# A change to a kernel

A Trainium2 kernel in Tile for eight cores. Each change is traced through the code before it is run; then its result is given, and at the end why.

## The inputs

From the reference program:

~~~python
D_MODEL = 1024
BATCH = 1
SEQ = 4096
DEPTH = 1
MEM_LEN = 256
EPS = 1e-6
LRU_WIDTH = D_MODEL
LRU_HEADS = 8
LRU_HEAD_DIM = LRU_WIDTH // LRU_HEADS
CONV_WIDTH = 4
LRU_C = 8.0
GLA_HEADS = 4
GLA_DV = D_MODEL // 8
GLA_DK = GLA_DV // 2
GLA_V_WIDTH = GLA_HEADS * GLA_DV
GLA_K_WIDTH = GLA_HEADS * GLA_DK
GLA_RANK = 16
GLA_TAU = 16.0
GLA_CHUNK = 64
XA_HEADS = 4
XA_HEAD_DIM = D_MODEL // 8
XA_WIDTH = XA_HEADS * XA_HEAD_DIM
MIX_WIDTH = LRU_WIDTH + GLA_V_WIDTH + XA_WIDTH
IN_SIZES = (LRU_WIDTH, GLA_K_WIDTH, GLA_K_WIDTH, GLA_V_WIDTH, GLA_RANK, XA_WIDTH, MIX_WIDTH)
IN_WIDTH = LRU_WIDTH + 2 * GLA_K_WIDTH + GLA_V_WIDTH + GLA_RANK + XA_WIDTH + MIX_WIDTH
kernel_name = "hybrid_rglru_gla_memxattn_parallel_heads"
_first_inputs = setup_float32
_narrow_inputs = setup_float32
~~~

The reference program's inputs, by name, type and shape, before any split over the cores:

~~~text
x: bfloat16 [1, 4096, 1024]
mem: bfloat16 [1, 256, 1024]
norm_g: bfloat16 [1, 1024]
mem_norm_g: bfloat16 [1, 1024]
w_in: bfloat16 [1, 1024, 4624]
conv_w: bfloat16 [1, 4, 1024]
conv_b: bfloat16 [1, 1024]
lru_w_a: bfloat16 [1, 8, 128, 128]
lru_b_a: bfloat16 [1, 8, 128]
lru_w_i: bfloat16 [1, 8, 128, 128]
lru_b_i: bfloat16 [1, 8, 128]
lru_lambda: bfloat16 [1, 1024]
gla_w_g2: bfloat16 [1, 16, 256]
gla_b_g: bfloat16 [1, 256]
gla_norm_g: bfloat16 [1, 512]
w_mem_kv: bfloat16 [1, 1024, 1024]
w_out: bfloat16 [1, 2048, 1024]
final_norm_g: bfloat16 [1024]
~~~

## The kernel

This version passes the check below. Parts that the changes do not touch are left out, as marked.

~~~python
import contextlib
import numpy as np
import concourse.bass as bass
from concourse import mybir
from concourse.libnrt import PhysicalAddress, get_dma_mask_from_physical, logical_to_physical_core_id
ACT = mybir.ActivationFunctionType
ALU = mybir.AluOpType
AX = mybir.AxisListType
F32 = mybir.dt.float32
F32R = mybir.dt.float32r
BF16 = mybir.dt.bfloat16
F16 = mybir.dt.float16
U8 = mybir.dt.uint8
ALL = ("core_a", "core_b", "hbm")
GROUPS = [list(range(8))]
T = 512
NB = 4
EPS = 1e-6
def input_shard_spec():
    return {"x": (None, ALL, None), "w_mem_kv": (None, None, ALL)}
def _tables():
    import ml_dtypes
    ident = np.eye(128, dtype=np.float32)
    j = np.arange(128)[:, None]
    i = np.arange(128)[None, :]
    cm = np.tile((j <= i).astype(np.uint8)[:, None, :], (1, 4, 1)).reshape(128, 512)
    sm = np.ones((128, 512), np.float32)
    sm[:, ::128] = 0.0
    rk = np.zeros((8, 128, 88), np.float32)
    for p in range(8):
        rk[p, :, p] = 1.0
        if p > 0:
            rk[p, :, 8 + p - 1] = 1.0
        rk[p, :, 16:24] = (np.arange(8) < p)
        for r in range(8):
            for r2 in range(8):
                rk[p, :, 24 + r * 8 + r2] = 1.0 if r < r2 < p else 0.0
    return ident.astype(ml_dtypes.bfloat16), ident.astype(np.float16), cm, sm, rk
def kernel(tc, ins, outs):
    nc = tc.nc
    es = contextlib.ExitStack()
    with es:
        E = mybir.EngineType
        es.enter_context(tc.manual_schedule(engines={E.PE, E.Activation, E.DVE}))
        _body(tc, nc, es, ins, outs[0])
def _to_rank0(tc, cc, sems, dst, src, entry):
    for arm in tc.SwitchCoreId([mybir.EngineType.Pool], n=128):
        rank = arm.logical % 8
# ... lines 49 to 55 left out
        else:
            if entry:
                cc.wait_entry_barrier(synchronizes=[])
            inc = sum(bin(get_dma_mask_from_physical(g, group[0])).count("1") for g in group[1:])
            for n, sem in enumerate(sems):
                cc.wait_inc(sem, inc, acquire=[dst(n)[:, 1:8]])
def _body(tc, nc, es, ins, out):
    ident_d, identh_d, cm_d, sm_d, rk_d = [nc.inline_tensor(a, name=f"tab{i}") for i, a in enumerate(_tables())]
    cst = es.enter_context(tc.sbuf_pool(name="cst", bufs=1))
    ps = es.enter_context(tc.psum_pool(name="ps", bufs=1))
    wpool = es.enter_context(tc.sbuf_pool(name="wp", bufs=5))
    wk = es.enter_context(tc.sbuf_pool(name="wk", bufs=2))
    lru_cm = tc.sbuf_pool(name="lru", bufs=1)
    lru = lru_cm.__enter__()
    early_cm = tc.sbuf_pool(name="early", bufs=1)
    early = early_cm.__enter__()
    def pt(shape, dt, tag, name):
        return ps.tile(shape, dt, tag=tag, bufs=4, name=name)
    xs = wpool.tile([128, NB, 1024], BF16, tag="w", name="xs")
    xv = ins["x"][0].rearrange("(b p) d -> p b d", p=128)
    win = ins["w_in"][0].rearrange("(k p) n -> p k n", p=128)
    wu = [wpool.tile([128, 8, 512], BF16, tag="w", name="w0")]
    for piece in ("x0", "w0", "x1", "w1", "w2", "w3", "x2", "x3"):
        i = int(piece[1])
        if piece[0] == "x":
            nc.sync.dma_start(out=xs[:, i, :], in_=xv[:, i, :])
        else:
            nc.sync.dma_start(out=wu[0][:, 2 * i:2 * i + 2, :], in_=win[:, 2 * i:2 * i + 2, 0:512])
    eps_t = cst.tile([128, 1], F32, name="eps_t")
    nc.vector.memset(eps_t[:], EPS)
    warm = cst.tile([128, 1], F32, name="warm")
    nc.scalar.activation(warm[:], eps_t[:], ACT.Sqrt)
    ngr = cst.tile([8, 128], BF16, name="ngr")
    nc.scalar.dma_start(out=ngr[:], in_=ins["norm_g"][:].rearrange("o (k p) -> (o k) p", p=128))
    identh = cst.tile([128, 128], F16, name="identh")
    nc.scalar.dma_start(out=identh[:], in_=identh_d[:])
    ident = cst.tile([128, 128], BF16, name="ident")
    nc.scalar.dma_start(out=ident[:], in_=ident_d[:])
    wg2 = cst.tile([128, 256], BF16, name="wg2")
    nc.vector.memset(wg2[:], 0.0)
    def load_w(c0, n, parts=1):
        t = wpool.tile([128, 8, n], BF16, tag="w", name=f"w{c0}")
        s = n // parts
        for i in range(parts):
            nc.sync.dma_start(out=t[:, :, i * s:(i + 1) * s], in_=win[:, :, c0 + i * s:c0 + (i + 1) * s])
        return t
    memx = wpool.tile([128, 2, 1024], BF16, tag="w", name="memx")
    nc.sync.dma_start(out=memx[:], in_=ins["mem"][0].rearrange("(b p) d -> p b d", p=128))
    for i in range(4):
        nc.sync.dma_start(out=wg2[32 * i:32 * i + 16, :], in_=ins["gla_w_g2"][0])
    wu.append(load_w(512, 512))
    wa = cst.tile([128, 8, 128], BF16, name="wa")
    wi = cst.tile([128, 8, 128], BF16, name="wi")
    nc.sync.dma_start(out=wa[:], in_=ins["lru_w_a"][0].rearrange("h i j -> i h j"))
    nc.sync.dma_start(out=wi[:], in_=ins["lru_w_i"][0].rearrange("h i j -> i h j"))
    wkv = cst.tile([128, 8, 128], BF16, name="wkv")
    nc.sync.dma_start(out=wkv[:], in_=ins["w_mem_kv"][0].rearrange("(k p) n -> p k n", p=128))
    wgl = cst.tile([128, 8, 32], BF16, name="wgl")
    nc.gpsimd.memset(wgl[:], 0.0)
    prow = [cst.tile([48, 128], BF16, name=f"prow{i}") for i in range(2)]
    PO = {}
    r0 = 0
    def prm(name, ap, n):
        nonlocal r0
        nc.gpsimd.dma_start(out=prow[r0 // 48][r0 % 48:r0 % 48 + n, :], in_=ap)
        PO[name] = r0
        r0 += n
    prm("mg", ins["mem_norm_g"][:].rearrange("o (k p) -> (o k) p", p=128), 8)
    prm("cb", ins["conv_b"][:].rearrange("o (k p) -> (o k) p", p=128), 8)
    prm("cw", ins["conv_w"][0].rearrange("w (k p) -> (w k) p", p=128), 32)
    nc.gpsimd.dma_start(out=wgl[:, :, 0:16], in_=win[:, :, 2048:2064])
    prm("ba", ins["lru_b_a"][0], 8)
    prm("bi", ins["lru_b_i"][0], 8)
    prm("lam", ins["lru_lambda"][:].rearrange("o (k p) -> (o k) p", p=128), 8)
    prm("bg", ins["gla_b_g"][:].rearrange("o (k p) -> (o k) p", p=128), 2)
    prm("gn", ins["gla_norm_g"][:].rearrange("o (k p) -> (o k) p", p=128), 4)
    ka = cst.tile([128, 8, T], BF16, tag="ka", name="ka")
    kdz, att = ka[:, 0:4, :], ka[:, 4:8, :]
    nc.gpsimd.memset(kdz, 0.0)
    nc.gpsimd.memset(att, 0.0)
    sm = cst.tile([128, 512], F32, name="sm")
    nc.gpsimd.dma_start(out=sm[:], in_=sm_d[:])
    pid = nc.gpsimd.partition_id()
    rk = cst.tile([128, 88], F32, name="rk")
    nc.gpsimd.dma_start(out=rk[:], in_=rk_d[bass.ds(pid, 1), :, :].rearrange("o p f -> (o p) f"))
    cm = cst.tile([128, 512], U8, name="cm")
    nc.sync.dma_start(out=cm[:], in_=cm_d[:])
    wqk = load_w(1024, 512)
    wv = load_w(1536, 512)
    wgx = load_w(2064, 512)
    fng = cst.tile([128, 1024], BF16, name="fng")
    nc.sync.dma_start(out=fng[:], in_=ins["final_norm_g"][:].partition_broadcast(128))
    fnr = cst.tile([8, 128], BF16, name="fnr")
    nc.sync.dma_start(out=fnr[:], in_=ins["final_norm_g"][:].rearrange("(k p) -> k p", p=128))
    ones = cst.tile([128, 1], BF16, name="ones")
    nc.vector.memset(ones[:], 1.0)
    mhalf = cst.tile([128, 16], F32, name="mhalf")
    nc.vector.memset(mhalf[:], -0.5)
    sz = cst.tile([128, 4, 2, 128], BF16, name="sz")
    gam = cst.tile([128, 8], F32, name="gam")
    def rstd_of(ss, n):
        rs = wk.tile([128, 1], F32, tag="rs", bufs=4, name="rs")
        nc.scalar.activation(rs[:], ss, ACT.Sqrt, bias=eps_t[:], scale=1.0 / n)
        return rs
    def sumsq(src):
        junk = early.tile([128, 1024], BF16, tag="junk", bufs=1, name="junk")
        ss = wk.tile([128, 1], F32, tag="ss", bufs=4, name="ss")
        nc.scalar.activation(junk[:], src, ACT.Square, accum_out=ss[:])
        return rstd_of(ss[:], 1024)
    def scaled(src, rs):
        rr = wk.tile([128, 1], F32, tag="rr", bufs=8, name="rr")
        nc.vector.reciprocal(rr[:], rs[:])
        h = early.tile([128, 1024], F16, tag="h", bufs=2, name="h")
        nc.vector.tensor_scalar(h[:], src, rr[:], None, ALU.mult)
        return h
    def h_T(h):
        tp = pt([128, 8, 128], F16, "aux", "tp")
        for k in range(8):
            nc.tensor.transpose(tp[:, k, :], h[:, k * 128:(k + 1) * 128], identh[:])
        return tp
    def g_evac(tp, g, dst):
        g = g.unsqueeze(2).to_broadcast([128, 8, 128])
        nc.vector.tensor_tensor(dst, tp[:], g, ALU.mult)
    hT = cst.tile([128, 8, T], F16, tag="hT", name="hT")
    mT = early.tile([128, 8, 256], F16, name="mT")
    glr = cst.tile([128, T], BF16, name="glr")
    pu = [pt([128, T], F32, "mm", "pu") for _ in range(4)]
    def x_diag(rs):
        dg = early.tile([128, 128], F16, tag="dg", bufs=2, name="dg")
        rr = wk.tile([128, 1], F32, tag="rr", bufs=8, name="rr")
        nc.vector.reciprocal(rr[:], rs[:])
        nc.vector.tensor_scalar(dg[:], identh[:], rr[:], None, ALU.mult)
        return dg
    def x_T(b, dg):
        for hf in range(2):
            tp = pt([128, 4, 128], F32, "aux", "tp")
            for k in range(4):
                nc.tensor.matmul(tp[:, k, :], lhsT=xs[:, b, (4 * hf + k) * 128:(4 * hf + k + 1) * 128], rhs=dg[:], start=True, stop=True)
            tps[b, hf] = tp
    def x_evac(b, hfs=(0, 1)):
        for hf in hfs:
            g = gam[:, 4 * hf:4 * hf + 4].unsqueeze(2).to_broadcast([128, 4, 128])
            nc.vector.tensor_tensor(hT[:, 4 * hf:4 * hf + 4, b * 128:(b + 1) * 128], tps[b, hf][:], g, ALU.mult)
    def u_q(b, *ms, ks=range(8)):
        sl = slice(128 * b, 128 * b + 128)
        for m in ms:
            for k in ks:
                nc.tensor.matmul(pu[m][:, sl], lhsT=wu[0][:, k, m * 128:(m + 1) * 128], rhs=hT[:, k, sl],
                                 start=(k == 0), stop=(k == 7))
    par = cst.tile([128, 48], F32, name="par")
    srcs = [(xs[:, b, :], gam[:], hT[:, :, b * 128:(b + 1) * 128]) for b in range(NB)]
    srcs += [(memx[:, b, :], par[:, 0:8], mT[:, :, b * 128:(b + 1) * 128]) for b in range(2)]
    tps = {}
    wz = cst.tile([128, T], BF16, name="wz")
    nc.vector.memset(wz[:], 0.0)
    def warm_pe(n):
        for _ in range(n):
            nc.tensor.matmul(pu[3][:], lhsT=wz[:, 0:128], rhs=wz[:], start=True, stop=True)
    par2 = cst.tile([128, 30], F32, name="par2")
    def params(i, dst):
        n = dst.shape[1]
        pp = pt([128, n], F32, "aux", "pp")
        nc.tensor.matmul(pp[:], lhsT=prow[i][0:n, :], rhs=identh[0:n, 0:n], start=True, stop=True)
        nc.vector.tensor_copy(dst[:], pp[:])
    warm_pe(8)
    pn = pt([128, 8], F32, "aux", "pn")
    nc.tensor.matmul(pn[:], lhsT=ngr[:], rhs=identh[0:8, 0:8], start=True, stop=True)
    junkv = early.tile([128, 512], BF16, name="junkv")
    ssA = wk.tile([128, 1], F32, tag="ss", bufs=4, name="ssA")
    ssB = wk.tile([128, 1], F32, tag="ssB", bufs=1, name="ssB")
    junk0 = early.tile([128, 1024], BF16, tag="junk", bufs=1, name="junk")
    nc.scalar.activation(junk0[:, 0:512], xs[:, 0, 0:512], ACT.Square, accum_out=ssA[:])
    nc.vector.tensor_tensor_reduce(junkv[:], xs[:, 0, 512:1024], xs[:, 0, 512:1024], 1.0 / 1024, EPS, ALU.mult, ALU.add, ssB[:])
    rs0 = wk.tile([128, 1], F32, tag="rs", bufs=4, name="rs")
    nc.scalar.activation(rs0[:], ssA[:], ACT.Sqrt, bias=ssB[:], scale=1.0 / 1024)
    rrs = [rs0] + [sumsq(srcs[b][0]) for b in range(1, NB)]
    dg0 = x_diag(rs0)
    x_T(0, dg0)
    nc.vector.tensor_copy(gam[:], pn[:])
    x_evac(0)
    warm_pe(2)
    u4 = (0, 1, 2, 3)
    u_q(0, *u4, ks=range(0, 4))
    x_T(1, x_diag(rrs[1]))
    x_evac(1)
    u_q(0, *u4, ks=range(4, 6))
    u_q(0, *u4, ks=range(6, 8))
    u_q(1, *u4, ks=range(0, 6))
    x_T(2, x_diag(rrs[2]))
    x_evac(2)
    u_q(1, *u4, ks=range(6, 8))
    u_q(2, *u4, ks=range(0, 4))
    x_T(3, x_diag(rrs[3]))
    x_evac(3)
    u_q(2, *u4, ks=range(4, 8))
    params(0, par)
    for b in (4, 5):
        tps[b] = scaled(srcs[b][0], sumsq(srcs[b][0]))
    def col(name, k=0, n=1):
        i = PO[name] + k
        return par[:, i:i + n] if i < 48 else par2[:, i - 48:i - 48 + n]
    def proj(w, off, n=128, mid=None):
        p = pt([n, T], F32, "mm", "pmm")
        for k in range(8):
            if k == 6 and mid:
                mid()
            nc.tensor.matmul(p[:], lhsT=w[:, k, off:off + n], rhs=hT[:, k, :], start=(k == 0), stop=(k == 7))
        return p
    uT = lru.tile([128, 8, 3 + T], BF16, name="uT")
    mlt = uT[:, :, 3:]
    uc = lru.tile([128, 8, T], BF16, tag="uc", name="uc")
    aa = lru.tile([128, 8, T], F32, name="aa")
    bx = lru.tile([128, 8, T], BF16, name="bx")
    sumr = cst.tile([128, 8], F32, name="sumr")
    hs = cst.tile([128, 24], BF16, name="hs")
    tcv = {}
    def uevac(m, p):
        nc.scalar.copy(uT[:, m, 3:], p[:])
        nc.gpsimd.tensor_copy(hs[:, 3 * m:3 * m + 3], uT[:, m, T:T + 3])
        w0 = PO["cw"] + m
        t = lru.tile([128, T], BF16, tag="tcv", bufs=4, name="tcv")
        nc.gpsimd.tensor_scalar(t[:, 3:], uT[:, m, 3:T], par[:, w0:w0 + 1], col("cb", m), ALU.mult, ALU.add)
        tcv[m] = t
    def conv(*ms, kks=(1, 2, 3)):
        for kk in kks:
            for m in ms:
                w0 = PO["cw"] + m
                dst = uc[:, m, 3:] if kk == 3 else tcv[m][:, 3:]
                nc.vector.scalar_tensor_tensor(dst, uT[:, m, 3 + kk:kk + T], par[:, w0 + 8 * kk:w0 + 8 * kk + 1], tcv[m][:, 3:], ALU.mult, ALU.add)
    def gates(m):
        pr = pt([128, T], F32, "aux", "pr")
        nc.tensor.matmul(pr[:, 3:], lhsT=wa[:, m, :], rhs=uc[:, m, 3:], start=True, stop=True)
        pi = pt([128, T], F32, "aux", "pi")
        nc.tensor.matmul(pi[:, 3:], lhsT=wi[:, m, :], rhs=uc[:, m, 3:], start=True, stop=True)
        return pr, pi
    def tanhs(m, g):
        nc.scalar.activation(aa[:, m, 3:], g[0][:, 3:], ACT.Tanh, bias=hb[:, m:m + 1], scale=0.5, accum_out=sumr[:, m:m + 1])
        nc.scalar.activation(bx[:, m, 3:], g[1][:, 3:], ACT.Tanh, bias=hb[:, 8 + m:9 + m], scale=0.5)
    def bx0(m):
        nc.vector.scalar_tensor_tensor(bx[:, m, 3:], bx[:, m, 3:], 1.0, uc[:, m, 3:], ALU.add, ALU.mult)
    def exps(m):
        a2 = lru.tile([128, T], F32, tag="a2", bufs=2, name="a2")
        nc.scalar.activation(aa[:, m, 3:], aa[:, m, 3:], ACT.Exp, bias=cc1[:, m:m + 1], scale=cc1[:, m:m + 1])
        nc.gpsimd.tensor_tensor(a2[:, 3:], aa[:, m, 3:], aa[:, m, 3:], ALU.mult)
        nc.gpsimd.tensor_scalar(mlt[:, m, 3:], a2[:, 3:], -0.25, 0.25, ALU.mult, ALU.add)
    spl = lru.tile([128, 2, T], F32, tag="spl", name="spl")
    for m in range(4):
        u_q(3, m)
        uevac(m, pu[m])
    pg = pt([128, T], F32, "aux", "pg")
    for k in range(8):
        r = 32 * (k % 4)
        nc.tensor.matmul(pg[r:r + 32, :], lhsT=wgl[:, k, :], rhs=hT[:, k, :], start=(k < 4), stop=(k >= 4), tile_position=(0, r))
    nc.scalar.copy(glr[:], pg[:])
    conv(0, kks=(1,))
    params(1, par2)
    hb = cst.tile([128, 16], F32, name="hb")
    nc.vector.tensor_scalar(hb[:], col("ba", 0, 16), 0.5, None, ALU.mult)
    nbg = cst.tile([128, 2], F32, name="nbg")
    nc.vector.tensor_scalar(nbg[:], col("bg", 0, 2), -1.0, None, ALU.mult)
    conv(0, kks=(2, 3))
    conv(1)
    splam = cst.tile([128, 8], F32, name="splam")
    nc.scalar.activation(splam[:], col("lam", 0, 8), ACT.Softplus, scale=-1.0)
    cc1 = cst.tile([128, 8], F32, name="cc1")
    ccT = cst.tile([128, 8], F32, name="ccT")
    cum = cst.tile([128, 2, T], F32, name="cum")
    kva = cst.tile([128, 8, 256], F32R, tag="kva", name="kva")
    kvs = cst.tile([128, 256], F32R, name="kvs")
    G = {}
    def decays():
        for t in range(2):
            pl = pt([128, T], F32, "aux", "pl")
            nc.tensor.matmul(pl[:], lhsT=wg2[:, t * 128:(t + 1) * 128], rhs=glr[:], start=True, stop=True)
            nc.scalar.activation(spl[:, t, :], pl[:], ACT.Softplus, bias=nbg[:, t:t + 1], scale=-1.0)
    for m in range(4, 8):
        p = proj(wu[1], (m - 4) * 128, mid=decays if m == 4 else None)
        if m == 4:
            uevac(m, p)
            nc.scalar.activation(warm[:], eps_t[:], ACT.Tanh)
            conv(2, 3)
            nc.vector.tensor_scalar(cc1[:], splam[:], -4.0, None, ALU.mult)
            nc.vector.tensor_scalar(ccT[:], splam[:], -4.0 * T, None, ALU.mult)
            G[0] = gates(0)
            hts = [h_T(tps[b]) for b in (4, 5)]
            for b in (4, 5):
                g_evac(hts[b - 4], *srcs[b][1:])
            tanhs(0, G[0])
            continue
        uevac(m, p)
        if m == 7:
            kvp = pt([128, 256], F32, "aux", "kvp")
            for k in range(8):
                nc.tensor.matmul(kvp[:], lhsT=wkv[:, k, :], rhs=mT[:, k, :], start=(k == 0), stop=(k == 7))
            nc.scalar.copy(kvs[:], kvp[:])
        G[m - 4] = gates(m - 4)
        tanhs(m - 4, G[m - 4])
        if m % 2:
            conv(m - 1, m)
    exps(0)
    hr = cst.tile([128, 8, 24], BF16, name="hr")
    with tc.collective(replica_groups=GROUPS, shared_outs=[hr[:]], sems=1) as cc:
        inc = cc.remote_dma_broadcast_einops(hr[:], hs[:], remote_sem=cc.sems[0], repeat="R p f -> S p R f")
        cc.wait_inc(cc.sems[0], inc, acquire=[hr[:]])
    with tc.collective(replica_groups=GROUPS, shared_outs=[kva[:]], sems=1) as cc:
        inc = cc.remote_dma_broadcast_einops(kva[:], kvs[:], remote_sem=cc.sems[0], repeat="R p f -> S p R f")
        cc.wait_inc(cc.sems[0], inc, acquire=[kva[:]])
    for t in range(2):
        nc.vector.tensor_tensor_scan(cum[:, t, :], sm[:], spl[:, t, :], 0.0, ALU.mult, ALU.add)
    qs = lru.tile([128, 2, T], BF16, tag="qs", name="qs")
    ks = lru.tile([128, 2, T], BF16, tag="ks", name="ks")
    vs = cst.tile([128, 4, 512], BF16, name="vs")
    c4 = cum[:].rearrange("p t (c i) -> p t c i", i=128)
    dm = spl
    sdec = cst.tile([128, 3, 2, 4], F32, name="sdec")
    dml = wk.tile([128, 2, 4], F32, tag="dml", bufs=1, name="dml")
    eq = lru.tile([128, 2, T], BF16, tag="eq", name="eq")
    ek = lru.tile([128, 2, T], BF16, tag="ek", name="ek")
    ld = cst.tile([128, 2], F32, name="ld")
    qd = cst.tile([128, 2, T], BF16, name="qd")
    for i in range(4):
        p = proj(wqk, 128 * i)
        G[4 + i] = gates(4 + i)
        if i < 2:
            nc.vector.tensor_scalar(qs[:, i, :], p[:], 0.125, None, ALU.mult)
        else:
            nc.vector.tensor_copy(ks[:, i - 2, :], p[:])
        tanhs(4 + i, G[4 + i])
        exps(i + 1)
        if i == 0:
            nc.vector.tensor_tensor(dml[:], c4[:, :, :, 63], c4[:, :, :, 127], ALU.subtract)
            nc.vector.tensor_reduce(ld[:], c4[:, :, :, 127], AX.X, ALU.add)
            for t in range(2):
                nc.vector.tensor_tensor(dm[:, t, :].rearrange("p (c i) -> p c i", i=128), c4[:, t],
                                        c4[:, t, :, 63:64].to_broadcast([128, 4, 128]), ALU.subtract)
        if i == 1:
            nc.scalar.activation(sdec[:, 0], c4[:, :, :, 63], ACT.Exp, scale=-1.0 / 16)
            nc.scalar.activation(sdec[:, 1], dml[:], ACT.Exp, scale=1.0 / 16)
            nc.scalar.activation(sdec[:, 2], c4[:, :, :, 127], ACT.Exp, scale=-1.0 / 16)
        if i == 2:
            nc.scalar.activation(ek[:], dm[:], ACT.Exp, scale=1.0 / 16)
            nc.scalar.activation(eq[:], dm[:], ACT.Exp, scale=-1.0 / 16)
    def pv_tile(c):
        p = pt([128, T], F32, "mm", "pv")
        for k in range(8):
            nc.tensor.matmul(p[:], lhsT=hT[:, k, c * 128:(c + 1) * 128], rhs=wv[:, k, :], start=(k == 0), stop=(k == 7))
        nc.scalar.copy(vs[:, c, :], p[:])
    for t in range(2):
        for hh in range(2):
            sl = slice(64 * hh, 64 * hh + 64)
            nc.vector.tensor_tensor(kdz[sl, 2 * t + hh, :], ks[sl, t, :], ek[sl, t, :], ALU.mult)
    for t in range(2):
        nc.vector.tensor_tensor(qd[:, t, :], qs[:, t, :], eq[:, t, :], ALU.mult)
    pv_tile(0)
    exps(5)
    hsel = wk.tile([128, 24, 8], F32, tag="hsel", bufs=1, name="hsel")
    nc.vector.tensor_tensor(hsel[:], hr[:].rearrange("p r f -> p f r"),
                            rk[:, 8:16].unsqueeze(1).to_broadcast([128, 24, 8]), ALU.mult)
    halo = wk.tile([128, 24], F32, tag="halo", bufs=1, name="halo")
    nc.vector.tensor_reduce(halo[:], hsel[:], AX.X, ALU.add)
    nc.vector.tensor_copy(uT[:, :, 0:3], halo[:].rearrange("p (m c) -> p m c", c=3))
    ct = wk.tile([128, 2, 8, 3], F32, tag="ct", bufs=1, name="ct")
    def wcol(name, k=0, n=8):
        return col(name, k, n).unsqueeze(2).to_broadcast([128, n, 3])
    for kk in range(4):
        nc.vector.tensor_tensor(ct[:, 1], uT[:, :, kk:kk + 3], wcol("cw", 8 * kk), ALU.mult)
        nc.vector.tensor_tensor(ct[:, 0] if kk < 3 else uc[:, :, 0:3], ct[:, 1], wcol("cb") if kk == 0 else ct[:, 0], ALU.add)
    pv_tile(1)
    exps(6)
    pv_tile(2)
    exps(7)
    ph = pt([128, 2, 8, 3], F32, "aux", "ph")
    for m in range(8):
        nc.tensor.matmul(ph[:, 0, m, :], lhsT=wa[:, m, :], rhs=uc[:, m, 0:3], start=True, stop=True)
# ... lines 430 to 435 left out
    qx = cst.tile([128, 4, T], F32R, tag="qx", name="qx")
    def qx_tile(h):
        p = proj(wgx, h * 128)
        nc.scalar.copy(qx[:, h, :], p[:])
    krT = cst.tile([128, 2, 4, 128], BF16, name="krT")
# ... lines 441 to 450 left out
    ae = cst.tile([128, 8, 2], F32, name="ae")
    sr3 = wk.tile([128, 8], F32, tag="sr3", bufs=1, name="sr3")
    nc.vector.tensor_reduce(sr3[:], ct[:, 0], AX.X, ALU.add)
    nc.vector.tensor_tensor(sumr[:], sumr[:], sr3[:], ALU.add)
    apre = wk.tile([128, 8], F32, tag="apre", bufs=1, name="apre")
# ... lines 456 to 478 left out
    kv = cst.tile([128, 4, 2, 128], BF16, name="kv")
    st = cst.tile([128, 2, 128], F32, name="st")
    gs = cst.tile([128, 130], F32, name="gs")
    gr = cst.tile([128, 8, 130], F32, name="gr")
    ar = cst.tile([128, 9, 16], F32, name="ar")
    nc.gpsimd.memset(ar[:, 0, :], 0.0)
    def sqrt_m(m):
        nc.scalar.activation(mlt[:, m, 3:], mlt[:, m, 3:], ACT.Sqrt)
    def lscan(m):
        nc.vector.tensor_tensor(bx[:, m, :], bx[:, m, :], mlt[:, m, :], ALU.mult)
        hj = lru.tile([128, T], F32, tag="a2", bufs=2, name="hj")
        nc.vector.tensor_tensor_scan(hj[:], aa[:, m, :], bx[:, m, :], 0.0, ALU.mult, ALU.add)
        return hj
    def lscans(*ms):
        prev = None
        for m in ms:
            hj = lscan(m)
            if prev is not None:
                nc.vector.tensor_copy(ae[:, m - 1, 1:2], prev[:, T - 1:T])
            prev = hj
        nc.vector.tensor_copy(ae[:, m, 1:2], prev[:, T - 1:T])
    def chunk_kv(c):
        pk = pt([128, 2, 128], F32, "aux", "pk")
        for t in range(2):
            for hh in range(2):
                sl = slice(64 * hh, 64 * hh + 64)
                nc.tensor.matmul(pk[sl, t, :], lhsT=krT[:, t, c, sl], rhs=vs[:, c, (2 * t + hh) * 128:(2 * t + hh + 1) * 128],
                                 start=True, stop=True, tile_position=(0, 64 * hh))
        for t in range(2):
            nc.scalar.activation(kv[:, c, t, :], pk[:, t, :], ACT.Copy, scale=sdec[:, 1, t, c:c + 1])
    sqrt_m(0)
    nc.scalar.activation(mlt[:, :, 0:3], mlt[:, :, 0:3], ACT.Sqrt)
    sqrt_m(1)
    chunk_kv(0)
# ... lines 513 to 518 left out
    qx_tile(2)
    sqrt_m(4)
    sqrt_m(5)
    qx_tile(3)
    sqrt_m(6)
    sqrt_m(7)
    vb = lru.tile([128, 4, 256], BF16, tag="qs", name="vb")
    nc.gpsimd.tensor_copy(vb[:], kva[:, 4:8, :])
    lscans(0, 1, 2, 3)
    for c in range(1, 4):
        for t in range(2):
            nc.vector.scalar_tensor_tensor(st[:, t, :], kv[:, 0, t, :] if c == 1 else st[:, t, :], sdec[:, 2, t, c:c + 1], kv[:, c, t, :], ALU.mult, ALU.add)
    nc.vector.tensor_copy(gs[:, 0:128].bitcast(BF16), st[:].rearrange("p t v -> p (t v)"))
    nc.vector.tensor_copy(gs[:, 128:130], ld[:])
    with tc.collective(replica_groups=GROUPS, shared_outs=[gr[:]], sems=1) as cc:
        inc = cc.remote_dma_broadcast_einops(gr[:], gs[:], remote_sem=cc.sems[0], repeat="R p f -> S p R f")
        cc.wait_inc(cc.sems[0], inc, acquire=[gr[:]])
    vmm = cst.tile([128, 2, 4, 128], BF16, name="vmm")
    pvt = pt([128, 2, 4, 128], BF16, "aux", "pvt")
    for h in range(4):
        for mb in range(2):
            nc.tensor.transpose(pvt[:, mb, h, :], vb[:, h, mb * 128:(mb + 1) * 128], ident[:])
    nc.scalar.copy(vmm[:], pvt[:])
    sg = cst.tile([128, 16, T], BF16, name="sg")
    wg = {i: load_w(2576 + 512 * i, 512) for i in (2, 3, 0, 1)}
    def gproj(m):
        return proj(wg[m // 4], (m % 4) * 128)
    def silu(m, p):
        nc.scalar.activation(sg[:, m, :], p[:], ACT.Silu)
    for m in (8, 9, 10, 11):
        silu(m, gproj(m))
    lscans(4, 5, 6)
    ldr = wk.tile([128, 2, 8], F32, tag="ldr", bufs=1, name="ldr")
    nc.vector.tensor_copy(ldr[:].rearrange("p t r -> p r t"), gr[:, :, 128:130])
    wl = wk.tile([128, 2, 8, 8], F32, tag="wl", bufs=1, name="wl")
    for t in range(2):
        nc.vector.tensor_tensor(wl[:, t], rk[:, 24:88].rearrange("p (r s) -> p r s", s=8),
                                ldr[:, t, :].unsqueeze(1).to_broadcast([128, 8, 8]), ALU.mult)
    wr = wk.tile([128, 2, 8], F32, tag="wr", bufs=1, name="wr")
    nc.vector.tensor_reduce(wr[:], wl[:], AX.X, ALU.add)
    nc.scalar.activation(wr[:], wr[:], ACT.Exp, scale=-1.0 / 16)
    lscans(7)
    with tc.collective(replica_groups=GROUPS, shared_outs=[ar[:, 1:9, :]], sems=1) as cc:
        inc = cc.remote_dma_broadcast_einops(ar[:, 1:9, :], ae[:].rearrange("p m e -> p (m e)"), remote_sem=cc.sems[0], repeat="R p f -> S p R f")
        cc.wait_inc(cc.sems[0], inc, acquire=[ar[:, 1:9, :]])
    sc = 128 ** -0.5
    pes = []
    def xa_scores(b):
        pe4 = late.tile([128, 4, 256], BF16, tag="pe", bufs=2, name="pe4") if b else lru.tile([128, 4, 256], BF16, tag="eq", name="pe4")
        nm = wk.tile([128, 4], F32, tag="nm", bufs=2, name="nm")
        nmx = wk.tile([128, 4], F32, tag="nmx", bufs=2, name="nmx")
        sums = wk.tile([128, 4], F32, tag="sums", bufs=2, name="sums")
        rsm = wk.tile([128, 4], F32, tag="rsm", bufs=2, name="rsm")
        pscrs = []
        for hp in range(2):
            pscr = pt([128, 2, 256], F32, "aux", "pscr")
            for i in range(2):
                nc.tensor.matmul(pscr[:, i, :], lhsT=qx[:, 2 * hp + i, b * 128:(b + 1) * 128], rhs=kva[:, 2 * hp + i, :], start=True, stop=True)
            nc.vector.tensor_reduce(nm[:, 2 * hp:2 * hp + 2], pscr[:], AX.X, ALU.max)
            nc.vector.tensor_scalar(nmx[:, 2 * hp:2 * hp + 2], nm[:, 2 * hp:2 * hp + 2], -sc, None, ALU.mult)
            pscrs.append(pscr)
        for h in range(4):
            nc.scalar.activation(pe4[:, h, :], pscrs[h // 2][:, h % 2, :], ACT.Exp, bias=nmx[:, h:h + 1], scale=sc, accum_out=sums[:, h:h + 1])
        yield
        for hp in range(2):
            nc.vector.reciprocal(rsm[:, 2 * hp:2 * hp + 2], sums[:, 2 * hp:2 * hp + 2])
            for h in (2 * hp, 2 * hp + 1):
                nc.vector.tensor_scalar(pe4[:, h, :], pe4[:, h, :], rsm[:, h:h + 1], None, ALU.mult)
        pes.append(pe4)
    def xa_T(b):
        ptT = pt([128, 4, 2, 128], BF16, "aux", "ptT")
        for h in range(4):
            for mb in range(2):
                nc.tensor.transpose(ptT[:, h, mb, :], pes[b][:, h, mb * 128:(mb + 1) * 128], ident[:])
        pT = late.tile([128, 4, 2, 128], BF16, tag="pT", bufs=2, name="pT") if b else lru.tile([128, 4, 2, 128], BF16, tag="ek", name="pT")
        nc.scalar.copy(pT[:], ptT[:])
        return pT
    def xa_pv(b, pT):
        pxo = pt([128, 4, 128], F32, "aux", "pxo")
        for h in range(4):
            for mb in range(2):
                nc.tensor.matmul(pxo[:, h, :], lhsT=vmm[:, mb, h, :], rhs=pT[:, h, mb, :], start=(mb == 0), stop=(mb == 1))
        bs = slice(b * 128, b * 128 + 128)
        nc.vector.tensor_tensor(sg[:, 12:16, bs], pxo[:], sg[:, 12:16, bs], ALU.mult)
    xa0 = xa_scores(0)
    next(xa0)
    nc.vector.tensor_tensor(wr[:], wr[:], rk[:, 16:24].unsqueeze(1).to_broadcast([128, 2, 8]), ALU.mult)
    s_c = lru.tile([128, 4, 2, 128], F32, tag="spl", name="s_c")
    for r in range(7):
# ... lines 608 to 623 left out
    sA = wk.tile([128, 8, 8], F32, tag="sA", bufs=1, name="sA")
    sE = wk.tile([128, 8, 8], F32, tag="sE", bufs=1, name="sE")
    nc.vector.tensor_copy(sA[:], arv[:, :, :, 0])
    nc.vector.tensor_copy(sE[:], arv[:, :, :, 1])
    sH = wk.tile([128, 8, 8], F32, tag="sH", bufs=1, name="sH")
# ... lines 629 to 631 left out
    h0 = cst.tile([128, 8], F32, name="h0")
    nc.vector.tensor_reduce(h0[:], sH[:], AX.X, ALU.add)
    def rescan(m):
        hh_ = lru.tile([128, T], BF16, tag="hh", bufs=2, name="hh_")
        nc.vector.tensor_tensor_scan(hh_[:], aa[:, m, :], bx[:, m, :], h0[:, m:m + 1], ALU.mult, ALU.add)
        nc.gpsimd.tensor_tensor(sg[:, m, :], hh_[:], sg[:, m, :], ALU.mult)
    osb = lru.tile([128, 4, T], BF16, tag="spl", name="osb")
    osq = lru.tile([128, 8, T], BF16, tag="uc", name="osq")
# ... lines 640 to 654 left out
    def pss_mm(h):
        for c in range(4):
            nc.tensor.matmul(pss[:, h, c:c + 1], lhsT=osq[:, h, c * 128:(c + 1) * 128], rhs=ones[:], start=True, stop=True)
    def gla_norm(h):
        pb = pt([128, T], F32, "aux", "pb")
        for c in range(4):
            nc.tensor.matmul(pb[:, c * 128:(c + 1) * 128], lhsT=rsb[:, 4 * h + c:4 * h + c + 1].to_broadcast([128, 128]), rhs=ident[:], start=True, stop=True)
        nc.vector.tensor_tensor(sg[:, 8 + h, :], osb[:, h], pb[:], ALU.mult)
# ... lines 663 to 675 left out
    ms = wk.tile([128, 16], F32, tag="ms", bufs=1, name="ms")
    nc.vector.tensor_scalar(ms[:], pss[:].rearrange("p h c -> p (h c)"), EPS, None, ALU.add)
    rst = wk.tile([128, 16], F32, tag="rst", bufs=1, name="rst")
    nc.gpsimd.tensor_tensor(rst[:], ms[:], mhalf[:], ALU.pow)
    rsb = wk.tile([128, 16], BF16, tag="rsb", bufs=1, name="rsb")
# ... lines 681 to 694 left out
    for i in (2, 3, 0, 1):
        w = wpool.tile([128, 4, 1024], BF16, tag="w", name=f"wo{i}")
        nc.sync.dma_start(out=w[:], in_=wov[:, 4 * i:4 * i + 4, :])
        wo.append(w)
    KO = list(range(8, 16)) + list(range(8))
    def op_mm(p, b, ns, k0, k1):
        bs = slice(b * 128, b * 128 + 128)
        for k in range(k0, k1):
            nc.tensor.matmul(p[:], lhsT=sg[:, KO[k], bs], rhs=wo[k // 4][:, k % 4, ns], start=(k == 0), stop=(k == 15))
    lru_cm.__exit__(None, None, None)
    late = es.enter_context(tc.sbuf_pool(name="late", bufs=1, reuse_waits="tile"))
    xr = wpool.tile([128, NB, 1024], BF16, tag="w", name="xr")
    nc.sync.dma_start(out=xr[:], in_=xv)
    zb = cst.tile([128, 2, 1024], F32, tag="hT", name="zb")
    def gather(shared, sems):
        return tc.collective(replica_groups=GROUPS, shared_outs=shared, sems=sems, alternate_barrier_sems=True)
    def to_rank0(cc, sems, dst, src, outs_, entry, own=None, act=False):
        _to_rank0(tc, cc, sems, dst, src, entry)
        last = len(sems) - 1
        eng = mybir.EngineType
        for arm in tc.SwitchCoreId([eng.SP, eng.Activation] if act else [eng.SP], n=128):
            if arm.logical % 8 == 0:
                for o, i in ([own] if own else [(outs_[n][:, 0], src[n]) for n in range(len(sems))]):
                    nc.sync.dma_start(out=o, in_=i)
                for n in range(len(sems) - act):
                    nc.sync.dma_start(out=outs_[n][:, 1:8], in_=dst(n)[:, 1:8])
                if act:
                    nc.scalar.dma_start(out=outs_[last][:, 1:8], in_=dst(last)[:, 1:8])
    HS = [slice(0, 512), slice(512, 1024)]
    ov = out[0].rearrange("(r b p) d -> b p r d", r=8, p=128)
    es2 = contextlib.ExitStack()
    for b in range(NB - 1):
        z = zb[:, b % 2]
        zf = late.tile([128, 1024], F32, tag="zf", bufs=2, name="zf")
        zo = late.tile([128, 1024], BF16, tag="zo", bufs=2, name="zo")
        rec = late.tile([128, 8, 1024], BF16, tag="rec", bufs=2, name="rec")
        sz2 = wk.tile([128, 2], F32, tag="sz2", bufs=2, name="sz2")
        ssz = wk.tile([128, 1], F32, tag="ssz", bufs=2, name="ssz")
        rr = wk.tile([128, 1], F32, tag="rr", bufs=8, name="rr")
        for n, ns in enumerate(HS):
# ... lines 735 to 749 left out
            jk = late.tile([128, 512], BF16, tag="jk", bufs=2, name="jk")
# ... lines 751 to 758 left out
            if n == 0 and b == NB - 2:
                sse = wk.tile([128, 1], F32, tag="sse", bufs=1, name="sse")
# ... lines 761 to 766 left out
        else:
            rq = wk.tile([128, 1], F32, tag="rq", bufs=1, name="rq")
# ... lines 769 to 776 left out
        else:
            cs = [slice(256 * i, 256 * i + 256) for i in (0, 2, 1, 3)]
            rec3 = [cst.tile([128, 8, 512], BF16, tag=t, name="rec3") for t in ("kva", "qx", "ka")]
# ... lines 780 to 783 left out
    HT = (76, 52)
    TO = (384, 460)
    JS = ((0, 3), (3, 8))
# ... lines 787 to 790 left out
    fnc = cst.tile([128, 8], F32, name="fnc")
    nc.vector.tensor_copy(fnc[:], pf[:])
    for i in range(2):
        zq[i] = late.tile([128, 8, HT[i]], BF16, tag=f"zq{i}", name="zq")
        zt[i] = late.tile([128, 8, HT[i]], BF16, tag=f"zt{i}", name="zt")
    def part_z(i, n):
        return pt([128, n, HT[i]], F32, "mm", "pzt")
    def part_mm(i, js, pz, j0):
        for j in js:
            p = pz[:, j - j0, :]
            ds = slice(j * 128, j * 128 + 128)
            nc.tensor.matmul(p, lhsT=xr[:, 3, ds], rhs=ident[:, TO[i] - 384:TO[i] - 384 + HT[i]], start=True, stop=False)
            for k in range(16):
                nc.tensor.matmul(p, lhsT=wo[k // 4][:, k % 4, ds], rhs=sg[:, KO[k], TO[i]:TO[i] + HT[i]], start=False, stop=(k == 15))
    def part_el(i, j0, j1, pz):
        n = j1 - j0
        nc.scalar.activation(zq[i][:, j0:j1], pz[:], ACT.Square, scale=1.0 / 32)
        nc.vector.tensor_tensor(zt[i][:, j0:j1], pz[:], fnc[:, j0:j1].unsqueeze(2).to_broadcast([128, n, HT[i]]), ALU.mult)
    def part_tp(i, q):
        return pt([HT[i], JS[q][1] - JS[q][0], 128], BF16, "aux", "ztp")
    def part_T(i, q, tp, js):
        for j in js:
            nc.tensor.transpose(tp[:, j - JS[q][0], :], zt[i][:, j, :], ident[:])
    def part_sq(i, pq, js):
        for j in js:
            nc.tensor.matmul(pq[:], lhsT=zq[i][:, j, :], rhs=ones[:], start=(j == 0), stop=(j == 7))
    def part_rr(i, pq):
        rs = wk.tile([HT[i], 1], F32, tag=f"rs3{i}", bufs=1, name="rs3")
        nc.scalar.activation(rs[:], pq[:], ACT.Sqrt, bias=eps_t[0:HT[i]])
        rr = wk.tile([HT[i], 1], F32, tag=f"rr3{i}", bufs=1, name="rr3")
        nc.vector.reciprocal(rr[:], rs[:])
        return rr
    def part_out(i, tps, rr):
        n_, to = HT[i], TO[i]
        zo = late.tile([n_, 1024], BF16, tag=f"zo3{i}", name="zo3")
        cs = [slice(128 * a, 128 * b) for a, b in JS]
        nc.scalar.activation(zo[:, cs[0]], tps[0][:].rearrange("p j d -> p (j d)"), ACT.Copy, scale=rr[:])
        nc.vector.tensor_scalar(zo[:, cs[1]], tps[1][:].rearrange("p j d -> p (j d)"), rr[:], None, ALU.mult)
        dst = (lambda n: rec3[n][0:n_]) if i == 0 else (lambda n: rec3[2][n_ * n:n_ * n + n_])
        to_rank0(cc, cc.sems[4 + 2 * i:6 + 2 * i], dst, [zo[:, c] for c in HS], [ov2[to:to + n_, :, c] for c in HS], False,
                 own=(ov2[to:to + n_, 0, :], zo[:]), act=(i == 1))
# ... lines 832 to 863 left out
~~~

## The check

Each version is built for the chip and then run in the instruction-level simulator with its race detector on. The run must end, and the outputs must be finite and agree with the reference within bounds. A version can fail by a data race, a semaphore race, a deadlock, NaN or inf, wrong values, a read of memory that it has not written, or a refusal by the build. The simulator fills memory that was never written with NaN and refuses most reads of bytes that still belong to an earlier tile. Tile gives a tile its slot at its first write; tiles of one tag take their slots in the order in which the code first writes them, while other ready work may be reordered; a deadlock over slots is found when the kernel is built. The race detector takes semaphore waits and drains, with what follows from them, as order. Queue order serves between TensorE's matmuls and transposes, except in the row-tile case below; on another engine it does not order a compute instruction's write after an earlier compute instruction's read, whatever the distance. It also counts as data races, when nothing orders them, two engines on one PSUM bank and 32-partition quadrant, reads included; two matmuls from different row tiles of one tiling mode into one bank and quadrant; and two Pool instructions in which different Q7 cores both read or both write the same 16 partitions, the cores being counted from each operand's start partition. A wait on an engine's compute instruction covers its earlier compute instructions. Most reads of SBUF or PSUM bytes last written under another tensor's name are refused, padding included.

## Change 1, to the kernel above

~~~diff
--- before.py
+++ after.py
@@ -17,7 +17,7 @@
 NB = 4
 EPS = 1e-6
 def input_shard_spec():
-    return {"x": (None, ALL, None), "w_mem_kv": (None, None, ALL)}
+    return {"x": (None, ALL, None), "mem": (None, ALL, None)}
 def _tables():
     import ml_dtypes
     ident = np.eye(128, dtype=np.float32)
@@ -99,8 +99,8 @@
         for i in range(parts):
             nc.sync.dma_start(out=t[:, :, i * s:(i + 1) * s], in_=win[:, :, c0 + i * s:c0 + (i + 1) * s])
         return t
-    memx = wpool.tile([128, 2, 1024], BF16, tag="w", name="memx")
-    nc.sync.dma_start(out=memx[:], in_=ins["mem"][0].rearrange("(b p) d -> p b d", p=128))
+    memx = wpool.tile([32, 1024], BF16, tag="w", name="memx")
+    nc.sync.dma_start(out=memx[:], in_=ins["mem"][0])
     for i in range(4):
         nc.sync.dma_start(out=wg2[32 * i:32 * i + 16, :], in_=ins["gla_w_g2"][0])
     wu.append(load_w(512, 512))
@@ -108,8 +108,7 @@
     wi = cst.tile([128, 8, 128], BF16, name="wi")
     nc.sync.dma_start(out=wa[:], in_=ins["lru_w_a"][0].rearrange("h i j -> i h j"))
     nc.sync.dma_start(out=wi[:], in_=ins["lru_w_i"][0].rearrange("h i j -> i h j"))
-    wkv = cst.tile([128, 8, 128], BF16, name="wkv")
-    nc.sync.dma_start(out=wkv[:], in_=ins["w_mem_kv"][0].rearrange("(k p) n -> p k n", p=128))
+    wkv = cst.tile([128, 8, 1024], BF16, tag="sg", name="wkv")
     wgl = cst.tile([128, 8, 32], BF16, name="wgl")
     nc.gpsimd.memset(wgl[:], 0.0)
     prow = [cst.tile([48, 128], BF16, name=f"prow{i}") for i in range(2)]
@@ -141,6 +140,9 @@
     cm = cst.tile([128, 512], U8, name="cm")
     nc.sync.dma_start(out=cm[:], in_=cm_d[:])
     wqk = load_w(1024, 512)
+    wkd = ins["w_mem_kv"][0].rearrange("(k p) n -> p k n", p=128)
+    for i in range(2):
+        nc.sync.dma_start(out=wkv[:, :, 512 * i:512 * i + 512], in_=wkd[:, :, 512 * i:512 * i + 512])
     wv = load_w(1536, 512)
     wgx = load_w(2064, 512)
     fng = cst.tile([128, 1024], BF16, name="fng")
@@ -162,22 +164,8 @@
         ss = wk.tile([128, 1], F32, tag="ss", bufs=4, name="ss")
         nc.scalar.activation(junk[:], src, ACT.Square, accum_out=ss[:])
         return rstd_of(ss[:], 1024)
-    def scaled(src, rs):
-        rr = wk.tile([128, 1], F32, tag="rr", bufs=8, name="rr")
-        nc.vector.reciprocal(rr[:], rs[:])
-        h = early.tile([128, 1024], F16, tag="h", bufs=2, name="h")
-        nc.vector.tensor_scalar(h[:], src, rr[:], None, ALU.mult)
-        return h
-    def h_T(h):
-        tp = pt([128, 8, 128], F16, "aux", "tp")
-        for k in range(8):
-            nc.tensor.transpose(tp[:, k, :], h[:, k * 128:(k + 1) * 128], identh[:])
-        return tp
-    def g_evac(tp, g, dst):
-        g = g.unsqueeze(2).to_broadcast([128, 8, 128])
-        nc.vector.tensor_tensor(dst, tp[:], g, ALU.mult)
     hT = cst.tile([128, 8, T], F16, tag="hT", name="hT")
-    mT = early.tile([128, 8, 256], F16, name="mT")
+    mT = early.tile([128, 8, 32], F16, name="mT")
     glr = cst.tile([128, T], BF16, name="glr")
     pu = [pt([128, T], F32, "mm", "pu") for _ in range(4)]
     def x_diag(rs):
@@ -203,8 +191,6 @@
                 nc.tensor.matmul(pu[m][:, sl], lhsT=wu[0][:, k, m * 128:(m + 1) * 128], rhs=hT[:, k, sl],
                                  start=(k == 0), stop=(k == 7))
     par = cst.tile([128, 48], F32, name="par")
-    srcs = [(xs[:, b, :], gam[:], hT[:, :, b * 128:(b + 1) * 128]) for b in range(NB)]
-    srcs += [(memx[:, b, :], par[:, 0:8], mT[:, :, b * 128:(b + 1) * 128]) for b in range(2)]
     tps = {}
     wz = cst.tile([128, T], BF16, name="wz")
     nc.vector.memset(wz[:], 0.0)
@@ -228,7 +214,7 @@
     nc.vector.tensor_tensor_reduce(junkv[:], xs[:, 0, 512:1024], xs[:, 0, 512:1024], 1.0 / 1024, EPS, ALU.mult, ALU.add, ssB[:])
     rs0 = wk.tile([128, 1], F32, tag="rs", bufs=4, name="rs")
     nc.scalar.activation(rs0[:], ssA[:], ACT.Sqrt, bias=ssB[:], scale=1.0 / 1024)
-    rrs = [rs0] + [sumsq(srcs[b][0]) for b in range(1, NB)]
+    rrs = [rs0] + [sumsq(xs[:, b, :]) for b in range(1, NB)]
     dg0 = x_diag(rs0)
     x_T(0, dg0)
     nc.vector.tensor_copy(gam[:], pn[:])
@@ -249,8 +235,18 @@
     x_evac(3)
     u_q(2, *u4, ks=range(4, 8))
     params(0, par)
-    for b in (4, 5):
-        tps[b] = scaled(srcs[b][0], sumsq(srcs[b][0]))
+    ssm = wk.tile([32, 1], F32, tag="ssm", bufs=1, name="ssm")
+    nc.scalar.activation(junk0[0:32, :], memx[:], ACT.Square, accum_out=ssm[:])
+    rsm_ = wk.tile([32, 1], F32, tag="rsm_", bufs=1, name="rsm_")
+    nc.scalar.activation(rsm_[:], ssm[:], ACT.Sqrt, bias=eps_t[0:32], scale=1.0 / 1024)
+    rrm = wk.tile([32, 1], F32, tag="rrm", bufs=1, name="rrm")
+    nc.vector.reciprocal(rrm[:], rsm_[:])
+    hm = early.tile([32, 1024], F16, name="hm")
+    nc.vector.tensor_scalar(hm[:], memx[:], rrm[:], None, ALU.mult)
+    i32 = wk.tile([128, 32], F32, tag="i32", bufs=1, name="i32")
+    nc.vector.tensor_reduce(i32[:], ident[:].rearrange("p (g q) -> p q g", q=32), AX.X, ALU.add)
+    i4 = early.tile([128, 128], F32R, name="i4")
+    nc.vector.tensor_copy(i4[:].rearrange("p (g q) -> p g q", q=32), i32[:].unsqueeze(1).to_broadcast([128, 4, 32]))
     def col(name, k=0, n=1):
         i = PO[name] + k
         return par[:, i:i + n] if i < 48 else par2[:, i - 48:i - 48 + n]
@@ -320,8 +316,24 @@
     cc1 = cst.tile([128, 8], F32, name="cc1")
     ccT = cst.tile([128, 8], F32, name="ccT")
     cum = cst.tile([128, 2, T], F32, name="cum")
-    kva = cst.tile([128, 8, 256], F32R, tag="kva", name="kva")
-    kvs = cst.tile([128, 256], F32R, name="kvs")
+    kva = cst.tile([128, 8, 384], F32R, tag="kva", name="kva")
+    kvs = cst.tile([128, 384], F32R, name="kvs")
+    kvh = cst.tile([128, 2, 512], F32R, tag="vs", name="kvh")
+    def mem_kv():
+        for n in range(2):
+            pkv = pt([128, 512], F32, "aux", "pkv")
+            for k in range(8):
+                r = 32 * (k % 4)
+                nc.tensor.matmul(pkv[r:r + 32, :], lhsT=mT[:, k, :], rhs=wkv[:, k, 512 * n:512 * n + 512], start=(k < 4), stop=(k >= 4), tile_position=(0, r))
+            nc.vector.tensor_copy(kvh[:, n, :], pkv[:])
+    def mem_sum():
+        pk2 = pt([128, 4, 32], F32, "aux", "pk2")
+        for h in range(4):
+            nc.tensor.matmul(pk2[:, h, :], lhsT=kvh[:, 0, h * 128:(h + 1) * 128], rhs=i4[:, 0:32], start=True, stop=True)
+        pv2 = pt([128, 512], F32, "aux", "pv2")
+        nc.tensor.matmul(pv2[:], lhsT=i4[:], rhs=kvh[:, 1, :], start=True, stop=True)
+        nc.scalar.copy(kvs[:, 0:128], pk2[:].rearrange("p h m -> p (h m)"))
+        nc.scalar.copy(kvs[:, 128:384].bitcast(BF16), pv2[:])
     G = {}
     def decays():
         for t in range(2):
@@ -337,17 +349,13 @@
             nc.vector.tensor_scalar(cc1[:], splam[:], -4.0, None, ALU.mult)
             nc.vector.tensor_scalar(ccT[:], splam[:], -4.0 * T, None, ALU.mult)
             G[0] = gates(0)
-            hts = [h_T(tps[b]) for b in (4, 5)]
-            for b in (4, 5):
-                g_evac(hts[b - 4], *srcs[b][1:])
+            tpm = pt([128, 8, 32], F16, "aux", "tpm")
+            for k in range(8):
+                nc.tensor.transpose(tpm[:, k, :], hm[:, k * 128:(k + 1) * 128], identh[0:32, 0:32])
+            nc.vector.tensor_tensor(mT[:], tpm[:], par[:, 0:8].unsqueeze(2).to_broadcast([128, 8, 32]), ALU.mult)
             tanhs(0, G[0])
             continue
         uevac(m, p)
-        if m == 7:
-            kvp = pt([128, 256], F32, "aux", "kvp")
-            for k in range(8):
-                nc.tensor.matmul(kvp[:], lhsT=wkv[:, k, :], rhs=mT[:, k, :], start=(k == 0), stop=(k == 7))
-            nc.scalar.copy(kvs[:], kvp[:])
         G[m - 4] = gates(m - 4)
         tanhs(m - 4, G[m - 4])
         if m % 2:
@@ -357,14 +365,10 @@
     with tc.collective(replica_groups=GROUPS, shared_outs=[hr[:]], sems=1) as cc:
         inc = cc.remote_dma_broadcast_einops(hr[:], hs[:], remote_sem=cc.sems[0], repeat="R p f -> S p R f")
         cc.wait_inc(cc.sems[0], inc, acquire=[hr[:]])
-    with tc.collective(replica_groups=GROUPS, shared_outs=[kva[:]], sems=1) as cc:
-        inc = cc.remote_dma_broadcast_einops(kva[:], kvs[:], remote_sem=cc.sems[0], repeat="R p f -> S p R f")
-        cc.wait_inc(cc.sems[0], inc, acquire=[kva[:]])
     for t in range(2):
         nc.vector.tensor_tensor_scan(cum[:, t, :], sm[:], spl[:, t, :], 0.0, ALU.mult, ALU.add)
     qs = lru.tile([128, 2, T], BF16, tag="qs", name="qs")
     ks = lru.tile([128, 2, T], BF16, tag="ks", name="ks")
-    vs = cst.tile([128, 4, 512], BF16, name="vs")
     c4 = cum[:].rearrange("p t (c i) -> p t c i", i=128)
     dm = spl
     sdec = cst.tile([128, 3, 2, 4], F32, name="sdec")
@@ -382,6 +386,10 @@
             nc.vector.tensor_copy(ks[:, i - 2, :], p[:])
         tanhs(4 + i, G[4 + i])
         exps(i + 1)
+        if i == 1:
+            mem_kv()
+        if i == 3:
+            mem_sum()
         if i == 0:
             nc.vector.tensor_tensor(dml[:], c4[:, :, :, 63], c4[:, :, :, 127], ALU.subtract)
             nc.vector.tensor_reduce(ld[:], c4[:, :, :, 127], AX.X, ALU.add)
@@ -395,6 +403,10 @@
         if i == 2:
             nc.scalar.activation(ek[:], dm[:], ACT.Exp, scale=1.0 / 16)
             nc.scalar.activation(eq[:], dm[:], ACT.Exp, scale=-1.0 / 16)
+    with tc.collective(replica_groups=GROUPS, shared_outs=[kva[:]], sems=1) as cc:
+        inc = cc.remote_dma_broadcast_einops(kva[:], kvs[:], remote_sem=cc.sems[0], repeat="R p f -> S p R f")
+        cc.wait_inc(cc.sems[0], inc, acquire=[kva[:]])
+    vs = cst.tile([128, 4, 512], BF16, tag="vs", name="vs")
     def pv_tile(c):
         p = pt([128, T], F32, "mm", "pv")
         for k in range(8):
@@ -522,8 +534,11 @@
     qx_tile(3)
     sqrt_m(6)
     sqrt_m(7)
-    vb = lru.tile([128, 4, 256], BF16, tag="qs", name="vb")
-    nc.gpsimd.tensor_copy(vb[:], kva[:, 4:8, :])
+    vmm = cst.tile([128, 2, 4, 128], BF16, name="vmm")
+    vga = kva[:, :, 128:384].bitcast(BF16).rearrange("p (m g) f -> p m g f", g=4)
+    for g in range(4):
+        gl = slice(32 * g, 32 * g + 32)
+        nc.gpsimd.tensor_copy(vmm[gl].rearrange("p m h d -> p m (h d)"), vga[gl, :, g, :])
     lscans(0, 1, 2, 3)
     for c in range(1, 4):
         for t in range(2):
@@ -533,13 +548,7 @@
     with tc.collective(replica_groups=GROUPS, shared_outs=[gr[:]], sems=1) as cc:
         inc = cc.remote_dma_broadcast_einops(gr[:], gs[:], remote_sem=cc.sems[0], repeat="R p f -> S p R f")
         cc.wait_inc(cc.sems[0], inc, acquire=[gr[:]])
-    vmm = cst.tile([128, 2, 4, 128], BF16, name="vmm")
-    pvt = pt([128, 2, 4, 128], BF16, "aux", "pvt")
-    for h in range(4):
-        for mb in range(2):
-            nc.tensor.transpose(pvt[:, mb, h, :], vb[:, h, mb * 128:(mb + 1) * 128], ident[:])
-    nc.scalar.copy(vmm[:], pvt[:])
-    sg = cst.tile([128, 16, T], BF16, name="sg")
+    sg = cst.tile([128, 16, T], BF16, tag="sg", name="sg")
     wg = {i: load_w(2576 + 512 * i, 512) for i in (2, 3, 0, 1)}
     def gproj(m):
         return proj(wg[m // 4], (m % 4) * 128)
@@ -573,7 +582,7 @@
         for hp in range(2):
             pscr = pt([128, 2, 256], F32, "aux", "pscr")
             for i in range(2):
-                nc.tensor.matmul(pscr[:, i, :], lhsT=qx[:, 2 * hp + i, b * 128:(b + 1) * 128], rhs=kva[:, 2 * hp + i, :], start=True, stop=True)
+                nc.tensor.matmul(pscr[:, i, :], lhsT=qx[:, 2 * hp + i, b * 128:(b + 1) * 128], rhs=kva[:, :, (2 * hp + i) * 32:(2 * hp + i) * 32 + 32], start=True, stop=True)
             nc.vector.tensor_reduce(nm[:, 2 * hp:2 * hp + 2], pscr[:], AX.X, ALU.max)
             nc.vector.tensor_scalar(nmx[:, 2 * hp:2 * hp + 2], nm[:, 2 * hp:2 * hp + 2], -sc, None, ALU.mult)
             pscrs.append(pscr)
~~~

### Trace

1. Hunks in order.
 - `input_shard_spec`: `mem` is split by rows (32 per core); `w_mem_kv` arrives whole (1024 columns).
 - `memx` becomes `[32, 1024]`, tag "w".
 - `wkv` becomes `[128, 8, 1024]` BF16, tag "sg", loaded in two pieces after `wqk`.
 - `scaled`, `h_T`, `g_evac` and `srcs` go; `mT` becomes `[128, 8, 32]`.
 - `rrs` now calls `sumsq(xs[:, b, :])`.
 - New: `ssm`, a second write to `junk0`, `rsm_`, `rrm`, `hm`, `i32`, `i4`.
 - `kva` grows to `[128, 8, 384]`, `kvs` to 384; `kvh` is new, tag "vs"; `mem_kv` and `mem_sum` use "aux" banks.
 - `tpm` takes an "aux" bank; the `kvp` block goes.
 - The `kva` collective moves after the `wqk` loop; `vs` gets tag "vs".
 - `vb` and its transposes go; four Pool copies fill `vmm`; `sg` gets tag "sg".
 - `xa_scores` reads `kva[:, :, 32h:32h+32]`.

2. Mem sharding and `memx`. Each core gets 256/8 = 32 rows, and `ins["mem"][0]` is `[32, 1024]`, which matches the tile. The 2 KiB tile fits a "w" slot sized by larger tiles. Readers are the Square and the `hm` scaling, both on partitions 0 to 31, which the DMA writes. This place is sound.

3. Tag "sg". `wkv` is 8*1024*2 = 16 KiB and `sg` is 16*512*2 = 16 KiB, with `bufs=1`. The last reader of `wkv` is `mem_kv()` at i == 1, on TensorE. The first printed write of `sg` is `silu(8, ...)`, much later in ACT order, and `mem_kv` needs nothing from `sg`. No cycle forms here.

4. Tag "vs". `kvh` is 2*512*4 = 4 KiB and `vs` is 4*512*2 = 4 KiB. The last reads of `kvh` are the `mem_sum()` matmuls at i == 3. The first write of `vs` is `nc.scalar.copy(vs[:, c, :], p[:])` in `pv_tile(0)`, after them in every engine's order. The slot passes forward, so this one closes as well.

5. `mem_kv` in PSUM. For k = 0, r = 0 with start; k = 3, r = 96 with start; k = 4, r = 0 accumulates; k = 7, r = 96 stops. Every output has 32 partitions in its own quadrant. The Trainium skill's PSUM page says that `first_mm` clears only the bank in the quadrants written, so the four groups do not clear one another. All use row tile 0, so no pair of row tiles arises. The output is 512 fp32, exactly one bank.

6. `mem_sum` values. `i32[p, q]` sums `ident[p, 32g + q]` over g, so it is 1 where p % 32 = q. `pk2[d, h, m]` then adds the four quadrant partials, and `pv2` gives the 32 V rows repeated four times over the partitions. `kvs[:, 128:384].bitcast(BF16)` is 256 words, or 512 BF16 values, which equals the `pv2` width. The arithmetic agrees.

7. `kva` indices. Rank R holds memory rows 32R to 32R+31. `kva[:, :, 32h:32h+32]` has 8*32 = 256 columns in memory order. In `vga`, R = 4m + g; the copy for g fills partitions 32g to 32g+31 with rows 128m + 32g + q, as `xa_pv` expects. `rhs` is `[128, 8, 32]` against an output `[128, 256]`: equal counts, though whether the builder wants equal ranks is not shown. Whether the F32R-to-F32R remote DMA alters the BF16 pairs packed into `kvs` is also not decided by the printed lines. The DMA page says that a float32r destination always casts, so this remains an open doubt about values.

8. Pool copies. `vmm[gl]` starts at partition 32 for g = 1, so core 0 serves partitions 32 to 47. A full-width instruction such as `nc.gpsimd.memset(ar[:, 0, :], 0.0)` serves them with core 2. No printed wait stands between that memset and the copy. Under the check's rule on Q7 cores this pair is a possible data race, if Tile adds no wait. It remains a suspicion to be ranked.

9. The rewritten `junk0`. Can a tile be written again after its tag has moved on? The lines in order:
 - `junk0 = early.tile([128, 1024], BF16, tag="junk", bufs=1, name="junk")`
 - `nc.scalar.activation(junk0[:, 0:512], ..., ACT.Square, accum_out=ssA[:])`
 - `rrs = [rs0] + [sumsq(xs[:, b, :]) for b in range(1, NB)]`
 - later, new: `nc.scalar.activation(junk0[0:32, :], memx[:], ACT.Square, accum_out=ssm[:])`

 `sumsq` itself makes `junk = early.tile(..., tag="junk", bufs=1, name="junk")`, in the same pool with the same tag and one slot.

10. Slot by hand. The ACT Square on `xs[:, 0, 0:512]` gives `junk0` the only slot. With b = 1, `sumsq` writes a second "junk" tile and needs that slot, which is free only once `junk0` is released. Tile's release depends on all accessors of the tile. Before the change the sole accessor was the first Square, so the slot freed at once. Now the accessors include the Square of `memx`, traced after b = 1, 2 and 3.

11. Can the `memx` Square run ahead? Its inputs are only `memx`, and `ssm` is a fresh slot, so data would allow it. `tc.manual_schedule(engines={E.PE, E.Activation, E.DVE})` is the obstacle: both Squares are on Activation, whose order follows the code. The b = 1 Square waits for the release of `junk0`; that release waits for the `memx` Square; the `memx` Square stands behind the b = 1 Square on ACT. The cycle is closed. A different name for the b = 1 tile does not help, since the tag and `bufs=1` decide the slot. This is a deadlock over slots, found when the kernel is built.

12. Does an escape exist in the removed code? Previously the two memory blocks each called `sumsq(srcs[b][0])` and so took a new "junk" tile in turn. The new line instead keeps the old handle alive across three later allocations, so nothing frees the slot between them.

13. Remaining places. `hm` `[32, 1024]` F16 is transposed with `identh[0:32, 0:32]` into `tpm[:, k, :]`, with 32 output columns of 2 bytes, an even count, aligned. `par[:, 0:8]` is the "mg" block written by `params(0, par)` earlier. The printed code from the opening of `early` up to `mem_sum`, which reads `i4`, contains no exit of it. SBUF growth is about 2.5 KiB in `cst`; the total cannot be formed because lines are left out. `_to_rank0` and the gla output are partly left out and do not bear on the finding.

14. Weighing. The slot cycle of steps 9 to 11 is certain under the ACT program order and is met at build, before any race or value could be seen. The Pool core pairing and the packed F32R transfer come after it and are less sure. The forecast is a deadlock: the "junk" tile of `sumsq` for b = 1 waits for `junk0`, whose last access lies behind it on the same engine.

Verdict before the run: it deadlocks (chance of passing: 5 in 100).

### Result

The version deadlocked.

~~~text
concourse.bass_interp.DeadlockException: Deadlock detected!
Tile junk_220 (needed by I-222, InstActivation from kernel.py::165) is waiting for a slot of tag 'junk' (without tag= or offset=, a tile's tag is its name) of pool 'early' (bufs=1); all of that tag's slots are held by junk_215.
Tile w1536_177 (needed by I-178, InstDMACopy from kernel.py::100) is waiting for a slot of tag 'w' of pool 'wp' (bufs=5); all of that tag's slots are held by memx_136, w0_115, w1024_173, w512_142, xs_114.
If the tiles on a line above must be live at the same time, raise bufs= for their tag or give some of them another tag.
Core 0, ins I-180, InstDMACopy from kernel.py::100 deadlocked waiting for instruction I-178, InstDMACopy from kernel.py::100 to start in instruction I-180
Core 0, ins I-224, InstActivation from kernel.py::160 deadlocked waiting for instruction I-222, InstActivation from kernel.py::165 to complete in instruction I-224
Core 0, ins I-227, InstActivation from kernel.py::165 deadlocked waiting for instruction I-222, InstActivation from kernel.py::165 to start in instruction I-227
Core 0, ins I-227, InstActivation from kernel.py::165 deadlocked waiting for instruction I-224, InstActivation from kernel.py::160 to start in instruction I-227
Core 0, ins I-229, InstActivation from kernel.py::160 deadlocked waiting for instruction I-227, InstActivation from kernel.py::165 to complete in instruction I-229
Core 0, ins I-229, InstActivation from kernel.py::160 deadlocked waiting for instruction I-224, InstActivation from kernel.py::160 to start in instruction I-229
Core 0, ins I-232, InstActivation from kernel.py::165 deadlocked waiting for instruction I-227, InstActivation from kernel.py::165 to start in instruction I-232
Core 0, ins I-232, InstActivation from kernel.py::165 deadlocked waiting for instruction I-229, InstActivation from kernel.py::160 to start in instruction I-232
Core 0, ins I-234, InstActivation from kernel.py::160 deadlocked waiting for instruction I-229, In
~~~

## Trying a fix

Step 11 found it: `junk_220`, needed by I-222, waits for `junk_215`, which is `junk0`, kept by the later `memx` Square. A fresh "junk" handle frees the slot; `w1536_177` follows from that stall. Step 8's suspected Pool pairing is mended too, by putting the `vmm` copies on VectorE.

~~~diff
--- before.py
+++ after.py
@@ -237,5 +237,6 @@
     params(0, par)
     ssm = wk.tile([32, 1], F32, tag="ssm", bufs=1, name="ssm")
-    nc.scalar.activation(junk0[0:32, :], memx[:], ACT.Square, accum_out=ssm[:])
+    junkm = early.tile([128, 1024], BF16, tag="junk", bufs=1, name="junk")
+    nc.scalar.activation(junkm[0:32, :], memx[:], ACT.Square, accum_out=ssm[:])
     rsm_ = wk.tile([32, 1], F32, tag="rsm_", bufs=1, name="rsm_")
     nc.scalar.activation(rsm_[:], ssm[:], ACT.Sqrt, bias=eps_t[0:32], scale=1.0 / 1024)
@@ -539,5 +540,5 @@
     for g in range(4):
         gl = slice(32 * g, 32 * g + 32)
-        nc.gpsimd.tensor_copy(vmm[gl].rearrange("p m h d -> p m (h d)"), vga[gl, :, g, :])
+        nc.vector.tensor_copy(vmm[gl].rearrange("p m h d -> p m (h d)"), vga[gl, :, g, :])
     lscans(0, 1, 2, 3)
     for c in range(1, 4):
~~~

Each "junk" tile now has one Square, so its slot passes forward in ACT order, and with it the stalled "w" loads proceed. No space is added. The `vmm` copies no longer let Pool core 0 serve partitions 32 to 47 beside a full-width Pool instruction. VectorE waits there for `kva`, which no peer withholds. Doubts left are the BF16 pairs sent as F32R, the ranks of the `xa_scores` matmul and the SBUF total. They leave a pass somewhat more likely than not. Chance of passing: 62 in 100.

The patched version passed the check.

The run confirms that the fresh "junk" handle cures the slot cycle, for the check; the patched version was not run on a chip. The move of the `vmm` copies was not tested alone, so the Pool fault that it guards against is not proven. It also adds an order that the slot cycle did not call for: `lscans(0, 1, 2, 3)`, next in VectorE's manual order, now stands behind copies that wait for `kva`. Another place for them is later in that order, before `xa_pv`, which was not run.

## Why change 1 failed

The rule that decides the case is Tile's: a tile's slot is released only after all of its accessors, however late in the code one stands, and the message agrees. In a one-slot tag on a manually ordered engine, the next tile's first write therefore must not stand in front of the old tile's last access. Before the change `junk0` had one access, and each memory block called `sumsq` and got its own tile.

On a chip. The build stops while the instructions are being ordered, so no program exists and nothing reaches a chip.

The trace in hindsight. Steps 9 to 11 decided it: one slot, `junk0` accessed again after b = 1, Activation in code order. Step 12 gives the right contrast with the removed `sumsq(srcs[b][0])`.

Step 13 is right in "SBUF growth is about 2.5 KiB in `cst`": per partition `kva` adds 4096 bytes, `kvs` adds 512, `kvh` shares the "vs" slot, and `wkv`'s own 2048 go, since it now shares the "sg" slot, which leaves 2560 bytes.

Step 7 left open the operand ranks and the packed F32R transfer. The patched version keeps those lines, so its pass answers both for the check alone. Step 8's Pool suspicion stays open in the runs shown: the first stopped at build, and the patched version no longer has those copies on Pool.

To carry over. When a change uses an old tile handle again after as many later tiles of its tag as the tag has slots, check whether the added access must wait, through a manually ordered engine's code order or through a dependency, for the later write that needs the old tile's slot.
